# A change to a kernel

A Trainium2 kernel in Tile. Each change is traced through the code before it is run; then its result is given, and at the end why.

## The inputs

From the reference program:

~~~python
D_MODEL = 1024
BATCH = 1
SEQ = 1024
DEPTH = 1
GRID_W = 64
CTX_LEN = 256
CHUNK = 64
NORM_EPS = 1e-6
F_TINY = 1e-30
DN_HEADS = 4
DN_DK = 128
DN_DV = 128
DN_QK = DN_HEADS * DN_DK
DN_V = DN_HEADS * DN_DV
CONV_K = 3
HG_HEADS = 4
HG_DK = 128
HG_DV = 128
HG_K = HG_HEADS * HG_DK
HG_V = HG_HEADS * HG_DV
N_GROUPS = 4
EXPERTS_PER_GROUP = 8
N_EXPERTS = N_GROUPS * EXPERTS_PER_GROUP
TOP_K_IN_GROUP = 2
D_EXPERT = D_MODEL // 2
MOE_BLOCK = 128
IN_SIZES = (2 * DN_QK + DN_V, DN_V, 2 * DN_HEADS, 2 * DN_HEADS, HG_K, 2 * HG_K, HG_V, HG_V, 2 * D_MODEL)
IN_SPLITS = tuple(sum(IN_SIZES[:i + 1]) for i in range(len(IN_SIZES) - 1))
N_IN = sum(IN_SIZES)
kernel_name = 'hybrid_deltanet_hgrn2_hmoe_dit'
F32 = jnp.float32
~~~

The reference program's inputs, by name, type and shape:

~~~text
x: float32 [1, 1024, 1024]
c: float32 [1, 1024]
ctx: float32 [1, 256, 1024]
c_ctx: float32 [1024]
w_ada: float32 [1, 1024, 6144]
b_ada: float32 [1, 6144]
g_mix: float32 [1, 1024]
g_ffn: float32 [1, 1024]
g_final: float32 [1024]
w_in: float32 [1, 1024, 6672]
dn_conv: float32 [1, 3, 1536]
dn_a_log: float32 [1, 2, 4]
dn_dt_bias: float32 [1, 2, 4]
dn_norm_g: float32 [1, 128]
hg_lb_logits: float32 [1, 512]
hg_norm_g: float32 [1, 128]
w_br_dn: float32 [1, 512, 1024]
w_br_hg: float32 [1, 512, 1024]
w_out: float32 [1, 1024, 1024]
w_router_grp: float32 [1, 1024, 4]
b_router_grp: float32 [1, 4]
w_router_exp: float32 [1, 1024, 32]
b_router_exp: float32 [1, 32]
w_exp_gate: float32 [1, 32, 1024, 512]
w_exp_up: float32 [1, 32, 1024, 512]
w_exp_down: float32 [1, 32, 512, 1024]
~~~

## The kernel

This version passes the check below. Parts that the changes do not touch are left out, as marked.

~~~python
import math
from contextlib import ExitStack
import numpy as np
import concourse.bass as bass
import concourse.tile as tile
from concourse import mybir
from concourse.masks import make_identity
from concourse._compat import with_exitstack
F32 = mybir.dt.float32
F32R = mybir.dt.float32r
I32 = mybir.dt.int32
U32 = mybir.dt.uint32
AF = mybir.ActivationFunctionType
ALU = mybir.AluOpType
PSUM = bass.MemoryType.PSUM
DRAM = bass.MemoryType.DRAM
P = 128
D = 1024
KT = 8
NC = 256
NL = 1024
NT = NC + NL
NE = 32
H = 4
EPS = 1e-6
F_TINY = 1e-30
C_Q, C_K, C_V, C_Z, C_BA = 0, 512, 1024, 1536, 2048
C_HQ, C_HF, C_HI, C_HG, C_GD, C_GH = 2064, 2576, 3600, 4112, 4624, 5648
# ... lines 29 to 34 left out
        same = p // 64 == q // 64
# ... lines 36 to 56 left out
    at, arr, n = {}, [], 0
    for key, m in parts.items():
        m = np.broadcast_to(np.asarray(m, np.float32), (P, m.shape[1]))
        at[key] = (n, m.shape[1])
# ... lines 61 to 63 left out
MASK_AT, MASKS = _masks()
@with_exitstack
def trunk_kernel(ctx, tc, x, c, ctxt, c_ctx, w_ada, b_ada, g_mix, g_ffn, g_final, w_in, dn_conv,
# ... lines 67 to 70 left out
    def mm(o, l, r, st=True, sp=True, **kw):
        return nc.tensor.matmul(o, l, r, start=st, stop=sp, **kw)
    def act(o, i, f, **kw):
        return nc.scalar.activation(o, i, f, **kw)
    def tt(e, o, a, b, op):
        return e.tensor_tensor(o, a, b, op=op)
    V, G, S = nc.vector, nc.gpsimd, nc.scalar
    LOG_EXP, EXP_TANH = "natural_log_exp_and_others", "exp_and_others"
    def rsqrt(y, x, t):
        act(y, x, AF.Ln)
        act(y, y, AF.Exp, scale=-0.5)
        V.scalar_tensor_tensor(t, y, -0.5, y, op0=ALU.mult, op1=ALU.mult)
        tt(V, t, t, x, ALU.mult)
        V.scalar_tensor_tensor(y, t, 1.5, y, op0=ALU.add, op1=ALU.mult)
    def rsqrt_few(y, x):
        tt(G, y, x, mhalf[:, :x.shape[1]], ALU.pow)
    def table(name):
        tc.keep_in_program_order(S.preload_act_table_set(name))
    def pool(stack, name, bufs=1, side="left"):
        return stack.enter_context(tc.tile_pool(name=name, bufs=bufs, side=side, reuse_waits="tile"))
    cst = pool(ctx, "cst")
    ps = ctx.enter_context(tc.tile_pool(name="ps", bufs=6, space=PSUM))
    psp = ctx.enter_context(tc.tile_pool(name="psp", bufs=2, space=PSUM))
    dram = ctx.enter_context(tc.tile_pool(name="dram", bufs=1, space=DRAM))
    def bank(name, shape=None):
        t = ps.tile([P, 512], F32, tag="ps", name=name)
        return t
    HALF = [slice(0, 64), slice(64, 128)]
    QUAD = [slice(32 * r, 32 * r + 32) for r in range(4)]
    ident = cst.tile([P, P], F32, name="ident")
    make_identity(nc, ident)
    ones = cst.tile([P, P], F32, name="ones")
    V.memset(ones, 1.0)
    mhalf = cst.tile([P, H], F32, name="mhalf")
    V.memset(mhalf, -0.5)
    NM2 = 6 * P
    mk = cst.tile([P, MASKS.shape[1] - NM2], F32, name="mk")
    def bm(name, d):
        a, n = MASK_AT[name, d]
        return mk[:, a - NM2:a - NM2 + n]
    modT = cst.tile([P, 48, 2], F32, name="modT")
# ... lines 112 to 115 left out
    hT = [(hl.tile([P, KT, NL], F32R, name="hl%d" % i), hc.tile([P, KT, NC], F32R, name="hc%d" % i)) for i in range(2)]
    def h_at(i, k, s0, n):
        return hT[i][1][:, k, s0:s0 + n] if s0 < NC else hT[i][0][:, k, s0 - NC:s0 - NC + n]
    winv = w_in[0].rearrange("(k p) f -> p k f", p=P)
    def load_w(view, c0, n, nk=KT):
        raw = wp.tile([P, KT, P], F32, name="wraw", bufs=2)
        nc.sync.dma_start(raw[:, :nk, :n], view[:, :, c0:c0 + n])
        hi = wp.tile([P, KT, P], F32R, name="whi")
        act(hi[:, :nk, :n], raw[:, :nk, :n], AF.Copy)
        lo = wp.tile([P, KT, P], F32R, name="wlo")
        tt(V, lo[:, :nk, :n], raw[:, :nk, :n], hi[:, :nk, :n].bitcast(F32), ALU.subtract)
        return hi, lo
    G1 = cst.tile([P, KT, 2], F32, name="G1")
    wv = w_ada[0].rearrange("(k p) f -> p k f", p=P)
    with tc.tile_pool(name="pa", bufs=2, reuse_waits="tile") as pa:
        cr = pa.tile([16, P], F32, name="cr", bufs=1)
        nc.sync.dma_start(cr[0:8, :], c[0].rearrange("(r p) -> r p", p=P))
        nc.sync.dma_start(cr[8:16, :], c_ctx.rearrange("(r p) -> r p", p=P))
        def load_rows():
            rows = pa.tile([P, P], F32, name="rows", bufs=1)
            nc.sync.dma_start(rows[0:48, :], b_ada[0].rearrange("(r p) -> r p", p=P))
            nc.sync.dma_start(rows[48:56, :], g_mix[0].rearrange("(r p) -> r p", p=P))
            nc.sync.dma_start(rows[56:64, :], g_ffn[0].rearrange("(r p) -> r p", p=P))
            for t in range(3):
                nc.sync.dma_start(rows[64 + 12 * t:76 + 12 * t, :], dn_conv[0, t].rearrange("(r p) -> r p", p=P))
            nc.sync.dma_start(rows[100:104, :], hg_lb_logits[0].rearrange("(r p) -> r p", p=P))
            nc.sync.dma_start(rows[104:105, :], dn_norm_g)
            nc.sync.dma_start(rows[105:106, :], hg_norm_g)
            return rows
        xin, wada = [], {}
        first_w = []
        def load_x(n):
            for t in range(len(xin), len(xin) + n):
                xin.append(pa.tile([P, D], F32, name="xt", bufs=6))
                nc.sync.dma_start(xin[t], ctxt[0][t * P:(t + 1) * P, :] if t < 2 else x[0][(t - 2) * P:(t - 1) * P, :])
        def load_ada(q):
            wada[q] = pa.tile([P, KT, 256], F32, name="wada", bufs=3)
            nc.sync.dma_start(wada[q], wv[:, :, q * 256:(q + 1) * 256])
        load_x(6)
        load_ada(4)
        rows = load_rows()
        sil = pa.tile([P, KT, 32], F32, name="sil", bufs=1)
# ... lines 158 to 162 left out
        silc = cst.tile([P, KT], F32, name="silc")
        V.tensor_copy(silc, sil[:, :, 0])
        fold = pa.tile([P, 2], F32, name="fold", bufs=1)
        V.tensor_reduce(fold, ident.rearrange("p (j a) -> p a j", a=32)[:, 0:2], axis=mybir.AxisListType.X, op=ALU.add)
        rs = cst.tile([P, 2, 10], F32, name="rs")
        xn = pa.tile([P, KT, NT], F32, name="xn", bufs=1)
        junk = hT[0][1].rearrange("p k n -> p (k n)")
        for t in range(10):
# ... lines 171 to 178 left out
            dg = pa.tile([P, P], F32, name="dg")
# ... lines 180 to 192 left out
        cols = cst.tile([P, 106], F32, name="cols")
# ... lines 194 to 225 left out
    lb = cst.tile([P, H], F32, name="lb")
    oml = cst.tile([P, H], F32, name="oml")
# ... lines 228 to 235 left out
    def hv(t):
        return t.rearrange("p (h f) -> p h f", h=H)
    def bc(ap, n):
        return ap.unsqueeze(2).to_broadcast([ap.shape[0], ap.shape[1], n])
    def bh(ap, n=H):
        return ap.unsqueeze(1).to_broadcast([P, n, ap.shape[1]])
    def pair_of(t, d):
        return t if d == 0 else (1 - t if t < 2 else 11 - t)
    def scr(name, shape):
        return dram.tile(shape, F32, name=name)
# ... lines 246 to 265 left out
    FULL = [(0, 256), (256, 512), (768, 512)]
    LAT = FULL[1:]
    def proj_parts(w, n, groups, evac):
        hi, lo = w
        for s0, N in groups:
            pt = psp.tile([P, 512], F32, name="pj")
# ... lines 272 to 280 left out
    def stream(chunks):
        w = load_w(winv, chunks[0][0], P)
        for i, (c0, f) in enumerate(chunks):
            nxt = load_w(winv, chunks[i + 1][0], P) if i + 1 < len(chunks) else None
            yield from f(w)
            w = nxt
    def woven(work, count, fill, total):
        done = n = 0
        for _ in work:
            n += 1
            while done < total * n // count:
                next(fill, None)
                done += 1
        while done < total:
            next(fill, None)
            done += 1
        return n
    def to_tm(pool, src, dst, h, bufs=1, scale=None, name="tm"):
        tm = pool.tile([P, 10, P], F32, name=name, bufs=bufs)
        for g0, n in ((0, 4), (4, 4), (8, 2)):
            pt = bank("ptm")
            for j in range(n):
                a = (g0 + j) * P
                nc.tensor.transpose(pt[:, j * P:(j + 1) * P], src(a), ident)
                yield
            pv = pt[:, :n * P].rearrange("p (a b) -> p a b", b=P)
            if scale is None:
                V.tensor_copy(tm[:, g0:g0 + n, :], pv)
            else:
                tt(V, tm[:, g0:g0 + n, :], pv, bc(scale[:, g0:g0 + n], P), ALU.mult)
        nc.sync.dma_start(dst[:, h * P:(h + 1) * P].rearrange("(t p) f -> p t f", p=P), tm)
    zr = wk.tile([P, 1283], F32, name="cb")[:, :1280]
    G.memset(zr, 0.0)
# ... lines 314 to 316 left out
    def dn_chunk(kind, h):
# ... lines 318 to 320 left out
        cb = wk.tile([P, 1283], F32, name="cb")
        for z in (0, 257, 1282):
            G.memset(cb[:, z:z + 1], 0.0)
        def pos(s0):
            return 1 + s0 if s0 < NC else 2 + s0
# ... lines 326 to 328 left out
        def post():
            a = 258 if lat_only else 1
            cv = wk.tile([P, 1283], F32, name="cv")
# ... lines 332 to 336 left out
            if kind < 2:
                act(cb[:, a:1282], o, AF.Square)
                dst = d_kq[1 - kind]
                if kind == 1:
                    nc.scalar.dma_start(dst[:, h, 0:NC], cv[:, 1:1 + NC])
                nc.scalar.dma_start(dst[:, h, NC:NT], cv[:, 258:1282])
            yield
            if kind < 2:
# ... lines 345 to 349 left out
                for j in range(lat_only, 4):
                    N = FOURTHS[j][1]
# ... lines 352 to 360 left out
    gsc = cst.tile([P, 2, 8], F32, name="gsc")
# ... lines 362 to 364 left out
    bet = cst.tile([P, 10, 8], F32, name="bet")
    gg = cst.tile([P, 10, 8], F32, name="gg")
    eg = cst.tile([P, 10, 8], F32, name="eg")
    er = cst.tile([P, 10, 8], F32, name="er")
    egl = cst.tile([P, 10, 2, 8], F32, name="egl")
    rkq = cst.tile([P, 2, 10, H], F32, name="rkq")
    rk, rq = rkq[:, 0], rkq[:, 1]
    rki = cst.tile([P, 10, H], F32, name="rki")
    rq2 = cst.tile([P, 10, H], F32, name="rq2")
    br = cst.tile([P, 10, 8], F32, name="br")
    br2 = cst.tile([P, 10, 8], F32, name="br2")
    def gates():
        raw = wp.tile([P, KT, P], F32, name="wraw", bufs=2)
        nc.sync.dma_start(raw[:, :, :16], winv[:, :, C_BA:C_BA + 16])
        both = wp.tile([P, KT, P], F32R, name="whi")
        act(both[:, :, 0:16], raw[:, :, :16], AF.Copy)
        tt(V, both[:, :, 16:32], raw[:, :, :16], both[:, :, 0:16].bitcast(F32), ALU.subtract)
        bq = wk.tile([32, NT], F32, name="row", bufs=1)
        for s0, N in FULL:
            pt = psp.tile([P, 512], F32, name="pj")
# ... lines 385 to 391 left out
        pv = wk.tile([P, 10, 16], F32, name="cat", bufs=1)
        V.tensor_copy(pv, pb[:, :, 0:16])
        tt(V, pv, pv, pb[:, :, 16:32], ALU.add)
        aa = wk.tile([P, 10, 8], F32, name="aa", bufs=1)
        ab = wk.tile([P, 10, 8], F32, name="ab", bufs=1)
        tt(V, aa, pv[:, :, 8:16], gsc[:, 1, :].unsqueeze(1).to_broadcast([P, 10, 8]), ALU.add)
        V.tensor_scalar(bet, pv[:, :, 0:8], -80.0, None, op0=ALU.max)
        act(bet, bet, AF.Exp, scale=-1.0)
        act(ab, aa, AF.Abs)
        act(ab, ab, AF.Exp, scale=-1.0)
        V.tensor_scalar(bet, bet, 1.0, None, op0=ALU.add)
        V.reciprocal(bet, bet)
        act(ab, ab, AF.Ln, bias=1.0)
        V.scalar_tensor_tensor(aa, aa, 0.0, ab, op0=ALU.max, op1=ALU.add)
        V.scalar_tensor_tensor(gg, aa, -1.0, gsc[:, 0, :].unsqueeze(1).to_broadcast([P, 10, 8]),
                               op0=ALU.mult, op1=ALU.mult)
        m2 = wk.tile([P, NM2], F32, name="m2", bufs=1)
        nc.sync.dma_start(m2, masks[:, :NM2])
        def b2(name, d):
            a, n = MASK_AT[name, d]
            return m2[:, a:a + n]
# ... lines 413 to 423 left out
    def norms():
        sk = wk.tile([P, 2, 10, H], F32, name="sk", bufs=1)
# ... lines 426 to 432 left out
        V.tensor_scalar(sk, sk, EPS, None, op0=ALU.add)
        act(rkq, sk, AF.Ln)
        act(rkq, rkq, AF.Exp, scale=-0.5)
        t_ = wk.tile([P, 2, 10, H], F32, name="skt", bufs=1)
        V.scalar_tensor_tensor(t_, rkq, -0.5, rkq, op0=ALU.mult, op1=ALU.mult)
        tt(V, t_, t_, sk, ALU.mult)
        V.scalar_tensor_tensor(rkq, t_, 1.5, rkq, op0=ALU.add, op1=ALU.mult)
# ... lines 440 to 448 left out
        rw = wk.tile([32, NT], F32, name="row", bufs=1)[:16, :]
        cat = wk.tile([P, 10, 16], F32, name="cat", bufs=1)
# ... lines 451 to 459 left out
    def dn_gram(p):
        lat = p >= 2
        tk = slice(p * P, (p + 1) * P)
        kq = s1.tile([P, H, 2, P], F32, name="kq", bufs=1)
# ... lines 464 to 472 left out
        for d in range(2):
            h4 = slice(d * 4, d * 4 + 4)
            i = d * 10 + pair_of(p, d)
            gm = s1.tile([P, H, 64], F32, name="gm")
# ... lines 477 to 482 left out
            dt = s1.tile([P, H, 64], F32, name="dt")
            act(dt.rearrange("p h i -> p (h i)"), pd[:, :256], AF.Exp)
            nb = s1.tile([P, H, 64], F32, name="nb")
            tt(G, nb, bh(bm("nst", d)), bc(br2[:, p, h4], 64), ALU.mult)
            an = s1.tile([P, H, 64], F32, name="an")
# ... lines 488 to 491 left out
            if lat:
                lr = s1.tile([P, H, 64], F32, name="lr")
                tt(G, lr, bh(bm("le", d)), bc(rk[:, p, :], 64), ALU.mult)
                att = s1.tile([P, H, 64], F32, name="att")
# ... lines 496 to 498 left out
    def dn_solve(d, t0, n):
        M = sv.tile([P, 16, 16], F32, name="sm", bufs=2)
        if n < 4:
            G.memset(M, 0.0)
        rows_ = slice(d * 10 + t0, d * 10 + t0 + n)
        src = d_an[rows_].rearrange("t c h (b r) (e i) -> b e (t c h) r i", b=4, e=4)
        for b_ in range(4):
            nc.sync.dma_start(M[32 * b_:32 * b_ + 8 * n], src[b_, b_])
        yield
        T = sv.tile([P, 16, 16], F32, name="sT", bufs=2)
        V.memset(T, 0.0)
        V.memset(T.rearrange("p a b -> p (a b)")[:, 0:256:17], 1.0)
        for k in range(1, 16):
            j = 15 - k if d == 0 else k
            o = slice(j + 1, 16) if d == 0 else slice(0, j)
            pr = sv.tile([P, 15, 15], F32, name="sp")
            tt(V, pr[:, :k, :k], T[:, o, o].rearrange("p i c -> p c i"),
               M[:, j, o].unsqueeze(1).to_broadcast([P, k, k]), ALU.mult)
            V.tensor_reduce(T[:, j, o], pr[:, :k, :k], axis=mybir.AxisListType.X, op=ALU.add)
        TT = sv.tile([P, 16, 16], F32, name="sTT")
        V.tensor_copy(TT, T.rearrange("p a b -> p b a"))
        yield
        dst = d_xy[rows_].rearrange("t c h x (b r) i -> b x (t c h) r i", b=4)
        for b_ in range(4):
            o = slice(16 * (b_ % 2), 16 * (b_ % 2) + 16)
            for x_, t_ in enumerate((TT, T)):
                (nc.scalar if x_ else nc.sync).dma_start(dst[b_, x_, :, :, o], t_[32 * b_:32 * b_ + 8 * n])
        yield
    CB = 3
    def dn_prep(t, d, out_):
# ... lines 529 to 534 left out
        an = dn.tile([P, H, 64], F32, name="an2")
        xy = dn.tile([P, H, 2, 32], F32, name="xy")
# ... lines 537 to 540 left out
        kt = dn.tile([P, H, P], F32, name="kt")
        nc.sync.dma_start(kt, hv(d_kt[tk, :]))
        vt = dn.tile([P, H, P], F32, name="vt", bufs=1)
        nc.sync.dma_start(vt, hv(d_vt[tk, :]))
        bb = dn.tile([P, H, P], F32, name="bb", bufs=1)
        nc.sync.dma_start(bb, d_row[d * 8:d * 8 + 4, tk].unsqueeze(0).to_broadcast([P, H, P]))
        wq = dn.tile([P, H, 2, P], F32, name="wq", bufs=CB)
        if lat:
            x["att"] = dn.tile([P, H, 64], F32, name="att2", bufs=CB)
            nc.sync.dma_start(x["att"], d_att[i].rearrange("p (h i) -> p h i", h=H))
            eb = dn.tile([P, H, P], F32, name="eb", bufs=1)
            nc.sync.dma_start(eb, d_row[d * 8 + 4:d * 8 + 8, tk].unsqueeze(0).to_broadcast([P, H, P]))
            qf = dn.tile([P, H, P], F32, name="qf", bufs=1)
# ... lines 554 to 556 left out
        bl = dn.tile([P, H, 64], F32, name="bl")
# ... lines 558 to 565 left out
        q1 = dn.tile([P, H, 32], F32, name="q1")
# ... lines 567 to 577 left out
        x11 = dn.tile([P, H, 32], F32, name="x11")
# ... lines 579 to 588 left out
        q2 = dn.tile([P, H, 32], F32, name="q2")
# ... lines 590 to 598 left out
        x["ke"] = dn.tile([P, H, P], F32, name="ke", bufs=CB)
# ... lines 600 to 610 left out
        x["u"] = dn.tile([P, H, P], F32, name="u", bufs=CB)
# ... lines 612 to 615 left out
        x["wq"] = wq
        out_.append(x)
        yield
    def dn_step(x, cc):
# ... lines 620 to 622 left out
        u = x["u"]
        if s is not None:
            pw = bank("pws")
            for h in range(H):
                if x["lat"]:
                    mm(hv(pw)[:, h, :], x["wq"][:, h, cc, :], s[:, h, :], h == 0, False, skip_group_check=True)
                else:
                    mm(hv(pw)[cs, h, :], x["wq"][:, h, cc, cs], s[:, h, :])
# ... lines 631 to 635 left out
        sn = dn.tile([P, H, P], F32, name="s%d" % d)
# ... lines 637 to 641 left out
        if x["lat"]:
            for h in range(H):
                mm(hv(pw)[qs, h, :], x["att"][cs, h, :], u[cs, h, :], False, h == H - 1, skip_group_check=True)
            o = dn.tile([P, 512], F32, name="o")
            act(o[qs], pw[qs, :], AF.Copy)
# ... lines 647 to 650 left out
    def cm(t, s0):
        if s0 < NC:
            return t[:, s0:NC]
        r0 = (s0 - NC) // 64
        return t[:, NC:].rearrange("p (c r) -> p r c", r=16)[:, r0:r0 + 8, :]
    def rm(pt, s0):
        return pt if s0 < NC else pt.rearrange("p (r c) -> p r c", c=64)
    def hg_f_chunk(d, h):
        def f(w):
            sg = hk.tile([P, NT], F32, name="sg", bufs=1)
            kk = hk.tile([P, 10, P], F32, name="kk").rearrange("p a b -> p (a b)")
            def evac(pt, s0, N):
                act(cm(sg, s0), rm(pt, s0), AF.Sigmoid)
                act(cm(kk, s0), rm(pt, s0), AF.Sigmoid, scale=-1.0)
            yield from proj_parts(w, P, FULL, evac)
            V.tensor_scalar(sg, sg, oml[:, h:h + 1], lb[:, h:h + 1], op0=ALU.mult, op1=ALU.add)
            V.tensor_scalar(sg, sg, F_TINY, None, op0=ALU.max)
            V.tensor_scalar(kk, kk, oml[:, h:h + 1], None, op0=ALU.mult)
            nc.sync.dma_start(d_hf[d, :, h, :], sg)
            nc.sync.dma_start(d_hk[d, :, h, :], kk)
        return C_HF + d * 512 + h * P, f
    def hg_q_chunk(h):
        def f(w):
            kk = hk.tile([P, 10, P], F32, name="kk").rearrange("p a b -> p (a b)")
            yield from proj_parts(w, P, LAT, lambda pt, s0, N: act(cm(kk, s0), rm(pt, s0), AF.Silu))
            nc.scalar.dma_start(d_hq[:, h, NC:NT], kk[:, NC:])
        return C_HQ + h * P, f
    def hg_v_chunk(h):
        def f(w):
            kk = hk.tile([P, 10, P], F32, name="kk").rearrange("p a b -> p (a b)")
            yield from proj_parts(w, P, FULL, lambda pt, s0, N: act(cm(kk, s0), rm(pt, s0), AF.Copy))
            yield from to_tm(hk, lambda t: kk[:, t:t + P], d_hv, h, 2, name="kk")
        return C_HI + h * P, f
    def gate_chunk(c0, silu, dst):
        def evac(pt, s0, N):
            t = gt.tile([P, 512], F32, name="gev")
            act(t, pt, AF.Tanh, scale=0.5)
            if silu:
                V.scalar_tensor_tensor(t, t, 1.0, pt, op0=ALU.add, op1=ALU.mult)
            (nc.sync if silu else nc.scalar).dma_start(dst[:, s0 - NC:s0 - NC + N], t)
        return c0, lambda w: proj_parts(w, P, LAT, evac)
    def ada2(f0):
        raw = am.tile([P, KT, P], F32, name="araw")
        nc.sync.dma_start(raw, wv[:, :, f0 * P:(f0 + 1) * P])
        tt(G, raw, raw, bc(silc, P), ALU.mult)
        acc = am.tile([P, P], F32, name="acc")
        V.tensor_reduce(acc, raw.rearrange("p k f -> p f k"), axis=mybir.AxisListType.X, op=ALU.add)
        pm = bank("pma")
        mm(pm[:, 0:1], acc, ones[:, 0:1])
        tt(V, modT[:, f0, 0:1], pm[:, 0:1], cols[:, f0:f0 + 1], ALU.add)
    def hg_prep(t, d, out_):
# ... lines 702 to 706 left out
        def fl(t_):
            return t_.rearrange("p h f -> p (h f)")
        f = hg.tile([P, H, P], F32, name="f")
        nc.sync.dma_start(f, d_hf[d, :, :, tk])
        ke = hg.tile([P, H, P], F32, name="k")
        nc.sync.dma_start(ke, d_hk[d, :, :, tk])
        if lat:
            q = hg.tile([P, H, P], F32, name="q")
            nc.sync.dma_start(q, d_hq[:, :, tk])
            qe = hg.tile([P, H, P], F32, name="qe")
            tt(G, qe, q, f, ALU.mult)
            x["qe"] = qe
            att = hg.tile([P, H, 64], F32, name="att2")
            x["att"] = aw[d]
        x["v"] = hg.tile([P, H, P], F32, name="v")
        nc.sync.dma_start(x["v"], hv(d_hv[tk, :]))
        tots = hg.tile([P, 512], F32, name="tots")
        tot, o = fl(f), 0
        def half(t_, a, b):
            return fl(t_).rearrange("p (n a i) -> p n a i", a=2, i=b)[:, :, a, :]
# ... lines 727 to 762 left out
        x["kt"] = hg.tile([P, H, P], F32, name="kt2")
        S.copy(fl(x["kt"]), pt)
        out_.append(x)
        yield
    def hg_step(xs):
        lat = xs[0]["lat"]
        ss = [st.get(("h", d)) for d in range(2)]
        if lat:
            for x in xs:
                x["po"] = bank("po")
                for h in range(H):
                    mm(hv(x["po"])[:, h, :], x["att"][:, h, :], x["v"][:, h, :], h == 0, False, skip_group_check=True)
        yield
        if lat:
            for x, s in zip(xs, ss):
                for h in range(H):
                    mm(hv(x["po"])[:, h, :], x["qe"][:, h, :], s[:, h, :], False, h == H - 1, skip_group_check=True)
        yield
        psus = [bank("psu") for x in xs]
        for x, psu in zip(xs, psus):
            for h in range(H):
                mm(hv(psu)[:, h, :], x["kt"][:, h, :], x["v"][:, h, :])
        for d, (x, s, psu) in enumerate(zip(xs, ss, psus)):
            sn = hg.tile([P, H, P], F32, name="hs%d" % d)
# ... lines 787 to 792 left out
            if lat:
                o = hg.tile([P, 512], F32, name="ho")
                act(o, x["po"], AF.Copy)
                c0 = (x["p"] - 2) * 8
                nc.scalar.dma_start(d_o[1, d].rearrange("(r c) f -> c r f", c=64)[c0:c0 + 8], o)
            yield
    FOURTHS = [(0, 2 * P), (NC, 3 * P), (NC + 3 * P, 3 * P), (NC + 6 * P, 2 * P)]
    pick = wk.tile([P, 8, 32], F32, name="pick", bufs=1)
    V.memset(pick, 0.0)
    V.memset(pick.rearrange("p a b -> p (a b)")[:, 0:256:33], 1.0)
    sums = wk.tile([P, 3 * P], F32, name="sums", bufs=1)
    V.memset(sums, 0.0)
    am_stack = ctx.enter_context(ExitStack())
    am = pool(am_stack, "am", 3)
    todo, first, post = [], [], iter(())
    for kind, h in [(kind, h) for kind in (1, 0, 2) for h in range(H)]:
        parts, count, after = dn_chunk(kind, h)
        for i, _ in enumerate(parts):
            if i == 0 or i > count // 2:
                next(post, None)
        for _ in post:
            pass
        post = after
        next(post)
        if (kind, h) == (1, 0):
            gates()
        if (kind, h) == (2, 0):
            am_stack.close()
            norms()
            s1 = pool(wk_stack, "s1", 2)
            todo = [lambda p=p: dn_gram(p) for p in (0, 1, 2, 3, 9, 8, 4, 5, 6, 7)]
            first = [dn_solve(d, 0, 4) for d in range(2)]
            todo[6:6] = [lambda: [next(g) for g in first]]
            todo[8:8] = [lambda: [next(g) for g in first]]
            todo[10:10] = [lambda: [next(g) for g in first]]
        if kind == 2:
            for _ in range(4 if h == 3 else 3):
                todo.pop(0)()
    for _ in post:
        pass
    wk_stack.close()
    dn_stack = ctx.enter_context(ExitStack())
    dn = pool(dn_stack, "dn", 2)
    yd = [[dn.tile([P, H, 64], F32, name="y%d%d" % (d, k), bufs=1) for k in range(2)] for d in range(2)]
# ... lines 837 to 841 left out
    FILL = 48 * H + 72 * 3 * H
    units = [(t, d) for t in range(10) for d in range(2)]
    def in_turn(*gens):
        gens = list(gens)
        while gens:
            for g in list(gens):
                if next(g, gens) is gens:
                    gens.remove(g)
                else:
                    yield
    def steps(x, d):
        for cc in range(2):
            yield from dn_step(x, cc if d == 0 else 1 - cc)
# ... lines 855 to 857 left out
        for _ in dn_prep(*u, ready):
            pass
    for i, (t, d) in enumerate(units):
        work = [steps(ready.pop(0), d)]
        if i + 2 < len(units):
            work.append(dn_prep(*units[i + 2], ready))
        for j in ((0, 1), (0,), (0, 1), (1, 2, 3), (2,), (2, 3), (3,))[i] if i < 7 else ():
            next(rest[j])
        woven(in_turn(*work), 10 if len(work) == 2 else 4, fill, FILL * (i + 1) // 20 - FILL * i // 20)
    for _ in fill:
        pass
    dn_stack.close()
    sv_stack.close()
    hk_stack.close()
    c_stack.close()
    def o_tile(b, t):
        ts_ = slice(t * P, (t + 1) * P)
        zt = od.tile([P, H, P], F32, name="zt")
        nc.sync.dma_start(zt, d_z[:, 4 * b:4 * b + 4, ts_])
        o = od.tile([P, 2, 512], F32, name="ot")
        nc.sync.dma_start(o, d_o[b, :, ts_, :].rearrange("a t f -> t a f"))
        o0 = o[:, 0, :]
        tt(G, o0, o0, o[:, 1, :], ALU.add)
        sq = o[:, 1, :]
        act(sq, o0, AF.Square)
        ms = od.tile([P, 3, H], F32, name="ms")
        V.tensor_reduce(ms[:, 0], hv(sq), axis=mybir.AxisListType.X, op=ALU.add)
        if b == 0:
            tt(V, ms[:, 0], ms[:, 0], rq2[:, 2 + t, :], ALU.mult)
# ... lines 887 to 891 left out
        def turn():
            pt = bank("pt")
            for h in range(H):
                nc.tensor.transpose(pt[:, h * P:(h + 1) * P], o0[:, h * P:(h + 1) * P], ident)
            V.scalar_tensor_tensor(hv(sq), hv(pt), cols[:, 104 + b:105 + b], zt, op0=ALU.mult, op1=ALU.mult)
            act(oT[b][:, 0, :, ts_], hv(sq), AF.Copy)
            tt(V, oT[b][:, 1, :, ts_], hv(sq), oT[b][:, 0, :, ts_].bitcast(F32), ALU.subtract)
        return turn
    lg = pool(ctx, "lg").tile([P, 8, 36], F32, name="lg")
    rt = pool(ctx, "rt")
    big_a = pool(ctx, "big_a")
    oT = [big_a.tile([P, 2, H, NL], F32R, name="big_a"), None]
    table(EXP_TANH)
    hg_stack = ctx.enter_context(ExitStack())
    od = pool(hg_stack, "od", 2)
    gt = pool(hg_stack, "gt", 2)
    hg = pool(hg_stack, "hg", 2)
    fill = [gate_chunk((C_Z if j < 4 else C_HG) + j % 4 * P, True, d_z[:, j, :]) for j in range(8)]
    fill += [gate_chunk(C_GD + j * P, False, d_g[:, j, :]) for j in range(16)]
    fill = stream(fill)
    nx = [hg.tile([P, H, P], F32, name="nx%d" % d, bufs=1) for d in range(2)]
    aw = [hg.tile([P, H, P], F32, name="aw%d" % d, bufs=1) for d in range(2)]
    for t in nx + aw:
        G.memset(t, 0.0)
    def hg_tile(t):
        xs = []
        preps = [hg_prep(t, d, xs) for d in range(2)]
        while sum(next(g, preps) is not preps for g in preps):
            yield
        yield from hg_step(xs)
        if t >= 2:
            turn = o_tile(0, t - 2)
            yield
            yield
            turn()
            yield
# ... lines 928 to 932 left out
    for _ in fill:
        pass
    hg_stack.close()
    def load_br(i, raw, hi, lo):
        b, m = divmod(i, 8)
        nc.sync.dma_start(raw, (w_br_dn, w_br_hg)[b][0].rearrange("(k p) f -> p k f", p=P)[:, :, m * P:m * P + P])
        act(hi, raw, AF.Copy)
        tt(V, lo, raw, hi.bitcast(F32), ALU.subtract)
        return hi, lo
    wos = [load_br(i, wp.tile([P, KT, P], F32, name="wraw", bufs=2)[:, :H], wp.tile([P, KT, P], F32R, name="whi")[:, :H],
                   wp.tile([P, KT, P], F32R, name="wlo")[:, :H]) for i in range(2)]
    l_stack.close()
    w_stack.close()
    table(LOG_EXP)
    d_row2 = scr("d_row2", [32, P])
    d_xn = scr("d_xn", [NL, D])
    d_y = scr("d_y", [NL, D])
    d_base = scr("d_base", [P, 1])
    big_b = pool(ctx, "big_b")
    oT[1] = big_b.tile([P, 2, H, NL], F32R, name="big_b")
    m_stack = ctx.enter_context(ExitStack())
    h_stack = ctx.enter_context(ExitStack())
    mc = [pool(h_stack, "mc0", 1, "right"), pool(m_stack, "mc1")]
    mb = pool(m_stack, "mb")
    wo_ = pool(m_stack, "wo", 2)
    mod2b = mb.tile([P, D], F32, name="mod2b")
    g2b = mb.tile([P, D], F32, name="g2b")
    mod3b = mb.tile([P, D], F32, name="mod3b")
    mgh = [mc[g].tile([P, KT, 512], F32R, name="mgh") for g in range(2)]
    mrows = mc[1].tile([P, 512], F32, name="part", bufs=8)[:32, :P]
    mcat = mb.tile([P, 32], F32, name="mcat")
# ... lines 964 to 975 left out
    wr = mb.tile([P, KT, 36], F32, name="wr")
    nc.scalar.dma_start(wr[:, :, 0:4], w_router_grp[0].rearrange("(k p) f -> p k f", p=P))
    nc.scalar.dma_start(wr[:, :, 4:36], w_router_exp[0].rearrange("(k p) f -> p k f", p=P))
    brt = mb.tile([P, 36], F32, name="brt")
    nc.scalar.dma_start(brt[:, 0:4], b_router_grp.to_broadcast([P, 4]))
    nc.scalar.dma_start(brt[:, 4:36], b_router_exp.to_broadcast([P, 32]))
    part = [[mc[g].tile([P, 512], F32, name="part", bufs=8) for g in range(2)] for m in range(8)]
    mgl = [[], []]
    def logit_parts():
        pm = bank("pmw")
        for k in range(KT):
            mm(pm[:, :36], modT[:, 24 + k, 0:1].to_broadcast([P, P]), wr[:, k, :], k == 0, k == KT - 1)
        tt(V, brt, brt, pm[:, :36], ALU.add)
        tt(V, wr, wr, mcat[:, 16:24].unsqueeze(2).to_broadcast([P, KT, 36]), ALU.mult)
    a_stack = ctx.enter_context(ExitStack())
    ma = pool(a_stack, "ma", 2)
    o_stack = ctx.enter_context(ExitStack())
    od = pool(o_stack, "od2", 3)
    turn_at = {3: 0, 5: 1, 7: 2, 8: 3, 10: 4, 11: 5, 13: 6, 14: 7}
    turns = [o_tile(1, t) for t in range(3)]
    wo = []
    def part_wo(g, k):
        if k == 0:
            wo.append((big_a, big_b)[g].tile([P, 2, KT, 512], F32R, name=("big_a", "big_b")[g]))
        raw = wo_.tile([P, 2, 512], F32, name="wraw")
        nc.sync.dma_start(raw, wov[:, k:k + 2, g * 512:g * 512 + 512])
        act(wo[g][:, 0, k:k + 2, :], raw, AF.Copy)
        tt(V, wo[g][:, 1, k:k + 2, :], raw, wo[g][:, 0, k:k + 2, :].bitcast(F32), ALU.subtract)
    def low_parts(m, sums):
        for g in range(2):
            mgl[g].append(mc[g].tile([P, 512], F32R, name="part", bufs=8))
            tt(G, mgl[g][m], sums[g], mgh[g][:, m, :].bitcast(F32), ALU.subtract)
    wov = w_out[0].rearrange("(k p) f -> p k f", p=P)
    sums = []
    for i in range(16):
        b, m = divmod(i, 8)
        hi, lo = wos[i]
        if i == 8:
            o_stack.close()
            mt = pool(a_stack, "mt", 4)
        if i < 14:
            wos.append(load_br(i + 2, ma.tile([P, H, P], F32, name="braw"),
                               ma.tile([P, H, P], F32R, name="bhi", bufs=3), ma.tile([P, H, P], F32R, name="blo", bufs=3)))
        for g in range(2):
            gs = slice(g * 512, g * 512 + 512)
            gd = ma.tile([P, 512], F32, name="gd")
# ... lines 1022 to 1028 left out
            if b == 0:
                V.scalar_tensor_tensor(part[m][g], gd, 1.0, pb, op0=ALU.add, op1=ALU.mult)
                t = turn_at.get(2 * m + g)
                if t is not None:
                    turns[t]()
                    if t + 3 < 8:
                        turns.append(o_tile(1, t + 3))
            else:
                tmp = mt.tile([P, 512], F32, name="btmp")
                V.scalar_tensor_tensor(tmp, gd, 1.0, pb, op0=ALU.add, op1=ALU.mult)
                tt(V, tmp, tmp, part[m][g], ALU.add)
                act(mgh[g][:, m, :], tmp, AF.Copy)
                sums.append(tmp)
                if g == 0 and m:
                    low_parts(m - 1, sums[-3:-1])
# ... lines 1044 to 1047 left out
    low_parts(7, sums[-2:])
    a_stack.close()
    mo = pool(m_stack, "mo", 2)
    x1s = mo.tile([P, 4, 512], F32, name="x1s", bufs=1)
    ss = mo.tile([P, 3, 8], F32, name="ss", bufs=1)
    AX = mybir.AxisListType.X
    tok = bm("tok", 0)
    def small(name, shape, dt=F32):
        return rt.tile([P] + shape, dt, name=name)
    def b3(ap, n):
        return ap.unsqueeze(2).to_broadcast([P, ap.shape[1], n])
    place = small("place", [2, 8])
    key = small("key", [2, 8])
# ... lines 1061 to 1065 left out
    tabled = []
    tb = small("tb", [NE])
    tbi = small("tbi", [NE], I32)
    ptab = psp.tile([P, 512], F32, name="pj")
    def choose(a, n):
        ts = slice(a, a + n)
        def tmp(name, shape):
            return mo.tile([P, 4] + shape, F32, name=name, bufs=1)[:, :n]
        def red(name, src, op=ALU.max):
            t = tmp(name, [1])[:, :, 0]
            V.tensor_reduce(t, src, axis=AX, op=op)
            return t
        def one_hot(w, src, mx, m):
            tt(V, w, src, b3(mx, m), ALU.is_equal)
            tt(V, w, w, bm("desc%d" % m, 0).unsqueeze(1).to_broadcast([P, n, m]), ALU.mult)
            tt(V, w, w, b3(red("wm", w), m), ALU.is_equal)
        def g8(t):
            return t.rearrange("p t (g e) -> p t g e", e=8)
        def b8(t):
            return t.unsqueeze(3).to_broadcast([P, n, 4, 8])
# ... lines 1086 to 1098 left out
        oh = mo.tile([P, 2, 4, NE], F32, name="oh", bufs=1)[:, :, :n]
# ... lines 1100 to 1115 left out
        V.tensor_scalar(den, e2, 1.0, None, op0=ALU.add)
# ... lines 1117 to 1119 left out
        wv_ = mo.tile([P, 2, 4, 2, NE], F32, name="wv", bufs=1)[:, :, :n]
# ... lines 1121 to 1127 left out
        pk = mo.tile([P, 2, 4, NE], F32, name="pk", bufs=1)[:, :, :n]
        tt(V, pk, oh, rank.unsqueeze(1).to_broadcast([P, 2, n, NE]), ALU.mult)
        V.tensor_reduce(place[:, :, ts], pk, axis=AX, op=ALU.add)
        rr = wo_.tile([P, KT, P], F32, name="wraw").rearrange("p (k t) f -> p k t f", k=2)[:, :, :n]
        for k in range(2):
# ... lines 1133 to 1139 left out
        tt(G, pk, oh, bm("e1024", 0).unsqueeze(1).unsqueeze(1).to_broadcast([P, 2, n, NE]), ALU.mult)
        V.tensor_reduce(key[:, :, ts], pk, axis=AX, op=ALU.add)
        tt(G, key[:, :, ts], key[:, :, ts], place[:, :, ts], ALU.add)
        if a + n == 8:
            V.tensor_scalar(tbi, ptab[:, 0:NE], 2048.0, None, op0=ALU.add)
            tabled.append(V.tensor_copy(tb, ptab[:, NE:2 * NE]))
    routes = []
    for q, (g, t) in enumerate([(g, t) for h, g in ((0, 0), (0, 1), (1, 1), (1, 0)) for t in range(4 * h, 4 * h + 4)]):
# ... lines 1148 to 1153 left out
        xr = mo.tile([P, 512], F32, name="xr", bufs=3)
        nc.sync.dma_start(xr, x[0][ts_, gs])
        po = bank("pout")
        i = 0
        for a_, j, k in [(a_, j, k) for ks in (range(KT - 1), (KT - 1,)) for a_, j in ((0, 0), (0, 1), (1, 0)) for k in ks]:
            mm(po, (mgh[t // 4][:, k, tc_], mgl[t // 4][k][:, tc_])[a_], wo[g][:, j, k, :], i == 0, i == 23)
            i += 1
            if i == 14 and routes:
                next(routes[-1])
        if routes:
            next(routes[-1])
        if q == 8:
            pick = choose(0, 4)
        if 8 <= q <= 12:
            next(pick, None)
        x1 = xr if last else x1s[:, t % 4, :]
        tt(V, po, po, mod2b[:, gs], ALU.mult)
        tt(V, x1, po, xr, ALU.add)
        nc.sync.dma_start(d_y[ts_, gs], x1)
        act(bank("sq"), x1, AF.Square, accum_out=ss[:, g, t:t + 1])
        if last:
            xt = mo.tile([P, D], F32, name="xt")
            sr = ss[:, 2, t:t + 1]
            tt(V, sr, ss[:, 0, t:t + 1], ss[:, 1, t:t + 1], ALU.add)
            V.tensor_scalar(sr, sr, 1.0 / D, EPS, op0=ALU.mult, op1=ALU.add)
            rsqrt_few(sr, sr)
            for j in range(2):
                js = slice(j * 512, j * 512 + 512)
                V.scalar_tensor_tensor(xt[:, js], x1 if j == g else x1s[:, t % 4, :], sr, g2b[:, js],
                                       op0=ALU.mult, op1=ALU.mult)
                tt(G, xt[:, js], xt[:, js], mod3b[:, js], ALU.add)
            nc.sync.dma_start(d_xn[ts_, :], xt)
        def route(g=g, t=t, x1=x1, last=last):
            h2 = mo.tile([P, 4, P], F32, name="h2")
# ... lines 1188 to 1193 left out
            for q in range(4):
                mm(pl[:, :36], h2[:, q, :], wr[:, 4 * g + q, :], q == 0, q == 3)
            if not last:
                S.copy(lg[:, t, :], pl[:, :36])
            else:
                tt(V, lg[:, t, :], lg[:, t, :], pl[:, :36], ALU.add)
                V.scalar_tensor_tensor(lg[:, t, :], lg[:, t, :], ss[:, 2, t:t + 1], brt, op0=ALU.mult, op1=ALU.add)
            yield
        routes.append(route())
        if q == 7:
            h_stack.close()
            spare = pool(h_stack, "more0", 1, "right")
            more = spare.tile([P, 4, 2048], F32, name="more0")
        if q == 11:
            more_b = big_b.tile([P, 4, 2048], F32, name="big_b")
    more_a = big_a.tile([P, 4, 2048], F32, name="big_a")
    pick = choose(4, 3)
    next(pick, None)
    next(routes[-1])
    next(routes[-1])
    rest = choose(7, 1)
    next(pick, None)
    next(rest)
    next(pick, None)
    for _ in rest:
        pass
    m_stack.close()
    more_r = pool(ctx, "raws").tile([P, 4, 2048], F32, name="raws")
    slots = [m[:, i] for m in (more, more_b, more_a, more_r) for i in range(4)]
    fc = pool(ctx, "fc")
    mod5b = fc.tile([P, D], F32, name="mod5b")
    nc.scalar.dma_start(mod5b.rearrange("p (k f) -> p k f", f=P),
                        d_row2[24:32, :].unsqueeze(0).to_broadcast([P, KT, P]))
    def late(name, shape):
        return fc.tile([P] + shape, F32, name=name)
# ... lines 1229 to 1231 left out
    ob = late("ob", [NE])
    V.tensor_reduce(ob, cmp_, axis=AX, op=ALU.add)
    inc = late("inc", [NE])
    V.tensor_tensor_scan(inc, ones[:, :NE], ob, 0.0, op0=ALU.mult, op1=ALU.add)
    pcol_ = bm("tok", 0)[:, 0:1]
    le = late("le", [NE])
    V.tensor_scalar(le, inc, pcol_, None, op0=ALU.is_le)
    ov = late("ov", [3])
    V.tensor_reduce(ov[:, 0:1], le, axis=AX, op=ALU.add)
    tt(V, le, le, ob, ALU.mult)
    V.tensor_reduce(ov[:, 1:2], le, axis=AX, op=ALU.add)
    V.tensor_scalar(ov[:, 0:1], ov[:, 0:1], float(NE - 1), None, op0=ALU.min)
    tt(V, ov[:, 2:3], pcol_, ov[:, 1:2], ALU.subtract)
# ... lines 1245 to 1248 left out
    ovi = fc.tile([1, 2, P], I32, name="ovi")
    for i in range(2):
        po_ = bank("pov")
        nc.tensor.transpose(po_[:1, :P], ov[:, i:i + 1], ident)
        V.tensor_copy(ovi[:, i, :], po_[:1, :P])
    me_stack = ctx.enter_context(ExitStack())
    me = pool(me_stack, "me", 2)
    def row_tile(pool_, i):
        t = pool_.tile([P, D], F32, name="xg%d" % i, bufs=1)
        G.memset(t, 0.0)
        return t
    xgs = [row_tile(me, i) for i in range(2)]
    n_raw = [0]
    def split(raw_src):
        i = n_raw[0]
        n_raw[0] += 1
        raw = slots[i if i < 16 else 4 + (i - 16) % 8]
        if i == 12:
            G.tensor_copy(raw[:, 0:1], tb[:, 0:1])
        nc.sync.dma_start(raw.rearrange("p (k f) -> p k f", f=raw_src.shape[-1]), raw_src)
        for a in (slice(0, 1024), slice(1024, 2048)):
            hi = me.tile([P, 1024], F32R, name="ehi", bufs=4)
            act(hi, raw[:, a], AF.Copy)
            lo = me.tile([P, 1024], F32R, name="elo", bufs=4)
            tt(V, lo, raw[:, a], hi.bitcast(F32), ALU.subtract)
            yield hi, lo
    def tr_split(src, n, name):
        pool_ = me if n == KT else lp
        th = pool_.tile([P, n, P], F32R, name=name + "h", bufs=n // 4)
        tl = pool_.tile([P, n, P], F32R, name=name + "l", bufs=n // 4)
        for g in range(n // 4):
            pt = bank("pt")
            for j in range(4):
                k = 4 * g + j
                nc.tensor.transpose(pt[:, j * P:(j + 1) * P], src[:, k * P:(k + 1) * P], ident)
            sl = slice(4 * g, 4 * g + 4)
            act(th[:, sl, :].rearrange("p a b -> p (a b)"), pt, AF.Copy)
            tt(V, tl[:, sl, :].rearrange("p a b -> p (a b)"), pt,
               th[:, sl, :].bitcast(F32).rearrange("p a b -> p (a b)"), ALU.subtract)
        return th, tl
    def expert(xg, wg, wu, wd, gather, gate, scatter):
        xg = xgs[xg]
        gather(xg)
        yield
        xh, xl = tr_split(xg, KT, "x")
        pgu = []
        for j, w in enumerate((wg, wu)):
            pg = bank("pg")
            pgu.append(pg)
            i = 0
            wv_ = w.rearrange("(k p) f -> p k f", p=P)
            for cc in range(2):
                for half, (hi, lo) in enumerate(split(wv_[:, 4 * cc:4 * cc + 4, :])):
                    for a_, b_ in ((xh, hi), (xl, hi), (xh, lo)):
                        for k in range(2):
                            mm(pg, a_[:, 4 * cc + 2 * half + k, :], b_[:, k * 512:(k + 1) * 512], i == 0, i == 23)
                            i += 1
                if j == 0:
                    yield
        yield
        hh = lp.tile([P, 512], F32, name="hh", bufs=1)
        act(hh, pgu[0], AF.Silu)
        tt(V, hh, hh, pgu[1], ALU.mult)
        th, tl = tr_split(hh, 4, "t")
        yo = lp.tile([P, D], F32, name="yo", bufs=3)
        po = [psp.tile([P, 512], F32, name="pj") for _ in range(2)]
        wv_ = wd.rearrange("(k p) f -> p k f", p=P)
        n = [0, 0]
        for cc in range(2):
            for k, (hi, lo) in enumerate(split(wv_[:, 2 * cc:2 * cc + 2, :])):
                for a_, b_ in ((th, hi), (tl, hi), (th, lo)):
                    for g in range(2):
                        mm(po[g], a_[:, 2 * cc + k, :], b_[:, g * 512:g * 512 + 512], n[g] == 0, n[g] == 11)
                        n[g] += 1
        yield
        for g in range(2):
            gs = slice(g * 512, g * 512 + 512)
            act(yo[:, gs], po[g], AF.Copy, scale=gate)
            tt(G, yo[:, gs], yo[:, gs], mod5b[:, gs], ALU.mult)
        scatter(yo)
        yield
    def gather_by(idx):
        return lambda xg: nc.gpsimd.indirect_dma_start(
            out=xg, out_offset=None, in_=d_xn[:, :], in_offset=bass.IndirectOffsetOnAxis(ap=idx, axis=0),
            bounds_check=NL - 1, oob_is_err=False)
    def scatter_by(idx):
        return lambda yo: nc.gpsimd.indirect_dma_start(
            out=d_y[:, :], out_offset=bass.IndirectOffsetOnAxis(ap=idx, axis=0), in_=yo, in_offset=None,
            bounds_check=NL - 1, oob_is_err=False, compute_op=ALU.add)
    def routed(e):
        return expert(e % 3, w_exp_gate[0, e], w_exp_up[0, e], w_exp_down[0, e],
               gather_by(tbi[:, e:e + 1]), tb[:, e:e + 1], scatter_by(tbi[:, e:e + 1]))
    runs = [routed(e) for e in range(NE)]
    with tc.issue_after(tabled[0].ins):
        for i in range(2):
            next(runs[i])
        for _ in range(3):
            next(runs[0])
    h_stack.close()
    lp = pool(h_stack, "lp", 1, "right")
    xgs.append(row_tile(lp, 2))
    gfb = lp.tile([P, D], F32, name="gfb")
    nc.scalar.dma_start(gfb, g_final.unsqueeze(0).to_broadcast([P, D]))
    next(runs[2])
    for e in range(NE):
        if e + 3 < NE:
            next(runs[e + 3])
        order = (e + 1, e, e + 1, e, e + 1)
        for i in order:
            if i < NE:
                next(runs[i])
    nb_ = nc.values_load(ovi[0:1, 1, 0:1], min_val=0, max_val=16)
    with tc.For_i(0, nb_, 1) as i:
        ei = nc.sync.value_load(ovi[0:1, 0, bass.ds(i, 1)], min_val=0, max_val=NE - 1)
        base = me.tile([P, 1], F32, name="base")
        nc.sync.dma_start(base, d_base[bass.ds(i, 1)].to_broadcast([P, 1]))
        kb = me.tile([P, 16], F32, name="kb")
        V.tensor_scalar(kb, key.rearrange("p k t -> p (k t)"), base, None, op0=ALU.subtract)
        pt = bank("ptov")
        for j in range(4):
            rr = lp.tile([P, 4, P], F32, name="rr", bufs=1)
# ... lines 1370 to 1373 left out
        to = me.tile([P, 1], F32, name="to")
        V.tensor_copy(to, pt[:, 1:2])
        toi = me.tile([P, 1], I32, name="toi")
        V.tensor_scalar(toi, pt[:, 0:1], 2048.0, None, op0=ALU.add)
        def at(w):
            return w[0][bass.ds(ei, 1)].rearrange("a k f -> (a k) f")
        for _ in expert(0, at(w_exp_gate), at(w_exp_up), at(w_exp_down),
                        gather_by(toi), to, scatter_by(toi)):
            pass
    me_stack.close()
    fp = pool(ctx, "fp", 8)
    xs = []
    for t in range(8):
        xs.append(fp.tile([P, D], F32, name="fx"))
        nc.sync.dma_start(xs[t], d_y[t * P:(t + 1) * P, :])
    for t in range(8):
        sr = fp.tile([P, 1], F32, name="fs")
        sq = fp.tile([P, D], F32, name="fq", bufs=2)
        act(sq, xs[t], AF.Square, accum_out=sr)
        V.tensor_scalar(sr, sr, 1.0 / D, EPS, op0=ALU.mult, op1=ALU.add)
        rsqrt_few(sr, sr)
        V.scalar_tensor_tensor(xs[t], xs[t], sr, gfb, op0=ALU.mult, op1=ALU.mult)
        nc.sync.dma_start(out[0][t * P:(t + 1) * P, :], xs[t])
_INS = ['x', 'c', 'ctx', 'c_ctx', 'w_ada', 'b_ada', 'g_mix', 'g_ffn', 'g_final', 'w_in', 'dn_conv',
        'dn_a_log', 'dn_dt_bias', 'dn_norm_g', 'hg_lb_logits', 'hg_norm_g', 'w_br_dn', 'w_br_hg', 'w_out',
        'w_router_grp', 'b_router_grp', 'w_router_exp', 'b_router_exp', 'w_exp_gate', 'w_exp_up', 'w_exp_down', 'masks']
_OUTS = [((1, 1024, 1024), 'float32')]
def kernel(**inputs):
    import concourse.bacc as _bacc
    import concourse.tile as _tile
    from concourse import mybir as _mybir
    from concourse.bass_utils import run_bass_kernel_spmd as _run
    nc = _bacc.Bacc("TRN2", target_bir_lowering=False, num_devices=1)
    arrays, args = {}, []
    for name in _INS:
        a = MASKS if name == "masks" else np.ascontiguousarray(inputs[name])
        arrays[f"in_{name}_dram"] = a
        args.append(nc.dram_tensor(f"in_{name}_dram", a.shape, _mybir.dt.from_np(a.dtype), kind="ExternalInput").ap())
    for i, (shape, dtype) in enumerate(_OUTS):
        dt = _mybir.dt.from_np(np.dtype(dtype))
        args.append(nc.dram_tensor(f"out_{i}_dram", shape, dt, kind="ExternalOutput").ap())
# ... lines 1415 to 1419 left out
~~~

## The check

Each version is built for the chip and then run in the instruction-level simulator with its race detector on. The run must end, and the outputs must be finite and agree with the reference within bounds. A version can fail by a data race, a semaphore race, a deadlock, NaN or inf, wrong values, a read of memory that it has not written, or a refusal by the build. The simulator fills memory that was never written with NaN and refuses most reads of bytes that still belong to an earlier tile. Tile gives a tile its slot at its first write; tiles of one tag take their slots in the order in which the code first writes them, while other ready work may be reordered; a deadlock over slots is found when the kernel is built. The race detector takes semaphore waits and drains, with what follows from them, as order. Queue order serves between TensorE's matmuls and transposes, except in the row-tile case below; on another engine it does not order a compute instruction's write after an earlier compute instruction's read, whatever the distance. It also counts as data races, when nothing orders them, two engines on one PSUM bank and 32-partition quadrant, reads included; two matmuls from different row tiles of one tiling mode into one bank and quadrant; and two Pool instructions in which different Q7 cores both read or both write the same 16 partitions, the cores being counted from each operand's start partition. A wait on an engine's compute instruction covers its earlier compute instructions. Most reads of SBUF or PSUM bytes last written under another tensor's name are refused, padding included.

## Change 1, to the kernel above

~~~diff
--- before.py
+++ after.py
@@ -1258,11 +1258,15 @@
         G.memset(t, 0.0)
         return t
     xgs = [row_tile(me, i) for i in range(2)]
+    order_ = list(range(16))
+    for i in range(16, 6 * NE + 6):
+        order_.append(order_[i - max(8, 12 - (i - 16) // 10)])
+    unused = [i for i in range(4, 16) if i not in order_[6 * NE - 24:]]
     n_raw = [0]
     def split(raw_src):
         i = n_raw[0]
         n_raw[0] += 1
-        raw = slots[i if i < 16 else 4 + (i - 16) % 8]
+        raw = slots[order_[i]]
         if i == 12:
             G.tensor_copy(raw[:, 0:1], tb[:, 0:1])
         nc.sync.dma_start(raw.rearrange("p (k f) -> p k f", f=raw_src.shape[-1]), raw_src)
@@ -1286,7 +1290,7 @@
             tt(V, tl[:, sl, :].rearrange("p a b -> p (a b)"), pt,
                th[:, sl, :].bitcast(F32).rearrange("p a b -> p (a b)"), ALU.subtract)
         return th, tl
-    def expert(xg, wg, wu, wd, gather, gate, scatter):
+    def expert(xg, wg, wu, wd, gather, gate, scatter, late_=False):
         xg = xgs[xg]
         gather(xg)
         yield
@@ -1311,7 +1315,7 @@
         tt(V, hh, hh, pgu[1], ALU.mult)
         th, tl = tr_split(hh, 4, "t")
         yo = lp.tile([P, D], F32, name="yo", bufs=3)
-        po = [psp.tile([P, 512], F32, name="pj") for _ in range(2)]
+        po = [bank("po") if late_ else psp.tile([P, 512], F32, name="pj") for _ in range(2)]
         wv_ = wd.rearrange("(k p) f -> p k f", p=P)
         n = [0, 0]
         for cc in range(2):
@@ -1327,17 +1331,23 @@
             tt(G, yo[:, gs], yo[:, gs], mod5b[:, gs], ALU.mult)
         scatter(yo)
         yield
-    def gather_by(idx):
+    def gather_by(idx, rows=d_xn):
         return lambda xg: nc.gpsimd.indirect_dma_start(
-            out=xg, out_offset=None, in_=d_xn[:, :], in_offset=bass.IndirectOffsetOnAxis(ap=idx, axis=0),
+            out=xg, out_offset=None, in_=rows[:, :], in_offset=bass.IndirectOffsetOnAxis(ap=idx, axis=0),
             bounds_check=NL - 1, oob_is_err=False)
     def scatter_by(idx):
         return lambda yo: nc.gpsimd.indirect_dma_start(
             out=d_y[:, :], out_offset=bass.IndirectOffsetOnAxis(ap=idx, axis=0), in_=yo, in_offset=None,
             bounds_check=NL - 1, oob_is_err=False, compute_op=ALU.add)
+    def last_rows(yo):
+        tt(V, xgs[0], xgs[0], yo, ALU.add)
+        normed(xgs[0], xgs[0], sr[:, 8:9])
+        nc.gpsimd.indirect_dma_start(
+            out=out[0], out_offset=bass.IndirectOffsetOnAxis(ap=tbi[:, NE - 1:NE], axis=0), in_=xgs[0], in_offset=None,
+            bounds_check=NL - 1, oob_is_err=False)
     def routed(e):
         return expert(e % 3, w_exp_gate[0, e], w_exp_up[0, e], w_exp_down[0, e],
-               gather_by(tbi[:, e:e + 1]), tb[:, e:e + 1], scatter_by(tbi[:, e:e + 1]))
+               gather_by(tbi[:, e:e + 1]), tb[:, e:e + 1], scatter_by(tbi[:, e:e + 1]) if e < NE - 1 else last_rows, e == NE - 1)
     runs = [routed(e) for e in range(NE)]
     with tc.issue_after(tabled[0].ins):
         for i in range(2):
@@ -1353,10 +1363,8 @@
     for e in range(NE):
         if e + 3 < NE:
             next(runs[e + 3])
-        order = (e + 1, e, e + 1, e, e + 1)
-        for i in order:
-            if i < NE:
-                next(runs[i])
+        for i in (e + 1, e, e + 1, e, e + 1) if e + 1 < NE else (e,):
+            next(runs[i])
     nb_ = nc.values_load(ovi[0:1, 1, 0:1], min_val=0, max_val=16)
     with tc.For_i(0, nb_, 1) as i:
         ei = nc.sync.value_load(ovi[0:1, 0, bass.ds(i, 1)], min_val=0, max_val=NE - 1)
@@ -1380,20 +1388,21 @@
         for _ in expert(0, at(w_exp_gate), at(w_exp_up), at(w_exp_down),
                         gather_by(toi), to, scatter_by(toi)):
             pass
-    me_stack.close()
-    fp = pool(ctx, "fp", 8)
-    xs = []
-    for t in range(8):
-        xs.append(fp.tile([P, D], F32, name="fx"))
-        nc.sync.dma_start(xs[t], d_y[t * P:(t + 1) * P, :])
-    for t in range(8):
-        sr = fp.tile([P, 1], F32, name="fs")
-        sq = fp.tile([P, D], F32, name="fq", bufs=2)
-        act(sq, xs[t], AF.Square, accum_out=sr)
+    def normed(dst, src, sr):
+        act(xgs[2], src, AF.Square, accum_out=sr)
         V.tensor_scalar(sr, sr, 1.0 / D, EPS, op0=ALU.mult, op1=ALU.add)
         rsqrt_few(sr, sr)
-        V.scalar_tensor_tensor(xs[t], xs[t], sr, gfb, op0=ALU.mult, op1=ALU.mult)
+        V.scalar_tensor_tensor(dst, src, sr, gfb, op0=ALU.mult, op1=ALU.mult)
+    xs = [slots[i][:, j:j + D] for i in unused[:4] for j in (0, D)]
+    sr = lp.tile([P, 9], F32, name="sr")
+    for t in range(8):
+        nc.sync.dma_start(xs[t], d_y[t * P:(t + 1) * P, :])
+    G.memset(xgs[0], 0.0)
+    gather_by(tbi[:, NE - 1:NE], d_y)(xgs[0])
+    for t in range(8):
+        normed(xs[t], xs[t], sr[:, t:t + 1])
         nc.sync.dma_start(out[0][t * P:(t + 1) * P, :], xs[t])
+    next(runs[NE - 1])
 _INS = ['x', 'c', 'ctx', 'c_ctx', 'w_ada', 'b_ada', 'g_mix', 'g_ffn', 'g_final', 'w_in', 'dn_conv',
         'dn_a_log', 'dn_dt_bias', 'dn_norm_g', 'hg_lb_logits', 'hg_norm_g', 'w_br_dn', 'w_br_hg', 'w_out',
         'w_router_grp', 'b_router_grp', 'w_router_exp', 'b_router_exp', 'w_exp_gate', 'w_exp_up', 'w_exp_down', 'masks']
~~~

### Trace

1. The diff, in order.
 - `order_` (198 entries) and `unused` are new Python lists; `split` takes `slots[order_[i]]`.
 - `expert` gains `late_`; with it `po` comes from `bank("po")` (pool `ps`, 6 banks) instead of `psp` tag `pj`.
 - `gather_by` gains `rows`.
 - `last_rows` is new: add, `normed`, plain indirect scatter into `out[0]`.
 - `routed(31)` uses `last_rows` and `late_=True`.
 - For e = 31 the main loop advances `runs[31]` once instead of twice.
 - `me_stack.close()` and pool `fp` go; `normed` writes its squares to `xgs[2]`; `xs` lies in unused slots; `sr` is a `[P, 9]` tile of `lp`.
 - `xgs[0]` is cleared and refilled from `d_y`; `next(runs[NE - 1])` comes last.

2. Does `order_` stay in range? An expert calls `split` for gate cc 0, 1, up cc 0, 1, down cc 0, 1: 6 calls. 32 experts make 192 and the loop body, traced once, makes 6 more: i = 0..197, and the length is 6*32+6 = 198. It fits.

3. Values of `order_`.
 - 16..25, lag 12: slots 4..13.
 - 26..35, lag 11: `order_[15..24]` = 15, 4, ..., 12.
 - 36..45, lag 10: the same ten.
 - 46..55, lag 9: `order_[37..46]` = 4..12, 4.
 - 56.., lag 8: `order_[48..55]` = 6, 7, 8, 9, 10, 11, 12, 4, repeating to 197.
 The slice from 168 holds exactly these eight, so `unused` = [5, 13, 14, 15]. Four slots of 2048 floats, two halves each, give the eight `xs` of `[P, 1024]`.

4. Can a slot of the closed pool `more0` (slots 0..3) be touched later? The prologue runs four steps of `runs[0]`: gather, gate cc 0, gate cc 1, both up pieces. That uses i = 0..3, before `h_stack.close()`. From 16 on no entry is below 4. At i = 12 the slot is still 12, so the `G.tensor_copy` line is unmoved.

5. Are the bytes of `xs` owned and written? Slot 5 belongs to `more_b` (pool `big_b`), slots 13..15 to `more_r` (pool `raws`), both on `ctx` and open. Each `xs[t]` is filled by `nc.sync.dma_start(xs[t], d_y[...])` before `normed` reads it. The earlier readers of slot 5 (last at i = 47) are ACT and Vector splits through the same tile, so the write-after-read is visible to the dependency tracking.

6. Steps of `runs[31]`. The yields are gather, gate cc 0, gate cc 1, up, down matmuls, scatter. The gather is at e = 28; e = 30 gives three; e = 31 gives the fifth. The PSUM result is then complete, and the last `next` runs the evacuation and `last_rows`. There is no StopIteration, as a sixth yield exists.

7. Can holding two `ps` banks across the loop deadlock? Four of six banks remain. The body takes `ptov`, two `pt`, two `pg`, one `pt`: six first writes. `ptov` is released after `to` and `toi`; each `pt` after its ACT and Vector reads; the `pg` pair after `hh`. At most `ptov`, `pg`, `pg` and one `pt` are wanted together, and no release among them depends on the held pair. Slots come from a free pool, not a fixed ring, so the held banks are skipped. The body's `po` uses both `pj` buffers, which expert 31 no longer holds. No cycle.

8. `yo` of expert 31 is created before the loop but first written after it. A slot is given at first write, so the body's `yo` takes its slot first, in write order. Three buffers suffice.

9. Is a bank shared by two engines? Each held bank is read only by `act(yo[:, gs], po[g], AF.Copy, scale=gate)` after its 12 matmuls, with `start` at 0 and `stop` at 11. Pool multiplies in SBUF only, so no Pool operand is in PSUM.

10. Space. `lp` printed: xg2 4096, gfb 4096, hh 2048, th and tl 4096, yo 12288, rr 2048, which is 28672 bytes. `sr` adds 36 before padding. `more0` held 32768 on the same side with `me` already open, so there is room; lines 1370 to 1373 are unseen. `fp` is gone and `me` was already there.

11. Names. `normed` and the tile `sr` are bound before the final `next`, when `last_rows` first looks them up. `sr` in `normed` is a parameter. `out=out[0]` evaluates the kernel argument, offset 0, shape [1024, 1024].

12. Value path. After the loop `d_y` holds everything but expert 31's first block. `G.memset(xgs[0], 0.0)` and the gather fetch those rows by `tbi[:, 31:32]`. `yo` has the same row-to-partition map and already includes gate and `mod5b`. The sum is normalised and scattered. Overflow rows of expert 31 went through the loop into `d_y`. Out-of-bound rows hold 0 plus a finite `yo`; EPS keeps the power finite, and the bounds check skips them. The plain scatter needs unique rows: a token is listed once per expert (the lines of `choose` are partly left out).

13. Does expert 31 read the wrong rows buffer? 31 % 3 = 1, so its input was `xgs[1]`; the loop uses `xgs[0]`, finished by its transposes before the memset. `xgs[2]` was last read for e = 29. Afterwards it is only written by ACT and read by nobody, so the only write-after-read there is the first ACT write behind the transposes of expert 29.

14. `normed`: `accum_out=sr[:, t:t+1]` overwrites, as `sr` was fresh in the old tail too. `rsqrt_few` takes `[P, 1]` with `mhalf[:, :1]`. Among the `normed` calls, reusing `xgs[2]` gives ACT-to-ACT write-after-write only.

15. Is the scatter into `out[0]` ordered after the eight `nc.sync` writes of `out[0]`? The data chain alone does not do it: `xgs[0]` and `sr[:, 8:9]` are disjoint from `xs`, and nothing else waits for those DMAs. The Trainium skill's DMA page says two DMAs are ordered only by a wait on the first one's completion semaphore. Here that wait must come from dependency tracking on the tensor `out`. Both accesses name the same tensor with overlapping ranges, the plain ones coming first in code order, a write-after-write the framework undertakes to synchronise. It is the first such pair on a kernel argument; every other rewritten DRAM buffer comes from the `dram` pool. No printed line shows argument tensors being excluded.

16. Is the `d_y` gather ordered after the scatters in the loop? `d_y` is a `dram` pool tile, and the old tail's reads relied on the same edge. Removing `me_stack.close()` only removes slot-release waits for `fp`; its tiles no longer exist, and exit closes `me` before the older left-side pools.

17. Weighing. Indices, slot lifetimes, bank counts, space and the value path close. The riskiest access is the indirect write of `out[0]` over rows just written by SP DMAs; it closes by tracked write-after-write on one tensor. If tracking left argument tensors out, it would be a data race. The expected result is a pass.

Verdict before the run: it passes the check (chance of passing: 77 in 100).

### Result

The version deadlocked.

~~~text
DeadlockException: Deadlock detected!
Tile ptov_19121 (needed by I-19096, BassTileLoopBlock from kernel.py::1369) is waiting for a slot of tag 'ps' of pool 'ps' (bufs=6); only 2 of that tag's slots are held (by po_19038, po_19039), but this control-flow block can't start until as many are free as its body uses.
If the tiles on a line above must be live at the same time, raise bufs= for their tag or give some of them another tag.
  line 1424, in kernel: with _tile.TileContext(nc) as tc:
~~~

## Trying a fix

The message says that the loop block of the overflow experts needs tag `ps` slots (6 buffers) while two `po` tiles are held, and that the block starts only when as many slots are free as its body uses. It gives no body count; the printed body writes six `ps` tiles: `ptov`, two `pt`, two `pg`, and a `pt` for `hh`. Four free slots cannot serve. Expert 31 fills `bank("po")` before the loop, but the shortened `(e,)` leaves its evacuation to the last `next`, after the loop. Block and release wait for each other, since the evacuation first writes expert 31's `yo`, which comes after the body's `yo` in write order; step 7 counted banks live together instead. The repair here empties PSUM before the loop and keeps only the final add after it. Returning `po` to `pj` without moving the evacuation would starve the body there. A result in `yo` occupies one of three buffers, and the body uses one.

~~~diff
--- before.py
+++ after.py
@@ -1316,5 +1316,5 @@
         th, tl = tr_split(hh, 4, "t")
         yo = lp.tile([P, D], F32, name="yo", bufs=3)
-        po = [bank("po") if late_ else psp.tile([P, 512], F32, name="pj") for _ in range(2)]
+        po = [psp.tile([P, 512], F32, name="pj") for _ in range(2)]
         wv_ = wd.rearrange("(k p) f -> p k f", p=P)
         n = [0, 0]
@@ -1330,4 +1330,6 @@
             act(yo[:, gs], po[g], AF.Copy, scale=gate)
             tt(G, yo[:, gs], yo[:, gs], mod5b[:, gs], ALU.mult)
+        if late_:
+            yield
         scatter(yo)
         yield
@@ -1364,5 +1366,5 @@
         if e + 3 < NE:
             next(runs[e + 3])
-        for i in (e + 1, e, e + 1, e, e + 1) if e + 1 < NE else (e,):
+        for i in (e + 1, e, e + 1, e, e + 1) if e + 1 < NE else (e, e):
             next(runs[i])
     nb_ = nc.values_load(ovi[0:1, 1, 0:1], min_val=0, max_val=16)
~~~

Expert 31 now finishes its matmuls and both evacuations before the loop, so no PSUM tile of `ps` or `pj` lives across it. Only its `yo` does, leaving two of three slots for the body's one. The extra yield makes seven steps: gather, five further steps before the loop, and `last_rows` at the end. No space is added. The remaining risk is a fault that the build hid, chiefly the ordering of the scatter into `out[0]` after the plain writes. Chance of passing: 80 in 100.

The patched version passed the check.

The pass confirms that clearing expert 31's banks before the loop ends the deadlock; it was not run on a chip. The patch cures the fault, giving up the late evacuation and separate `ps` banks. One phrase overstates, "only the final add": `last_rows` also normalises and scatters. No hunk was tested alone.

## Why change 1 failed

The rule, taken from the message: a control-flow block is admitted as a whole, once its tags have the free slots that its body uses, and no release inside it comes before that. Before the change, two steps at e = 31 carried `runs[31]` through its evacuation and scatter ahead of `tc.For_i`, so no accumulator was live when the block was due to start.

On a chip. The build stops while the instructions are being ordered, so no program exists and nothing reaches a chip.

The trace in hindsight. Step 7 asked the right question and listed the six first writes that are printed; lines 1370 to 1373 of the body are left out. It then let them be taken one by one as releases inside the body came. "At most `ptov`, `pg`, `pg` and one `pt` are wanted together" treats the loop as straight-line code. That the block may start with four banks free was assumed, not checked. Step 17 repeats the error where it says that the bank counts close.

Step 6 rightly placed the matmuls before the loop and the evacuation after it, and step 7 rightly took from that two banks held across the loop. The slot sequence in step 3 and the 28672 bytes in step 10 recount correctly. The doubt of step 15, which it closed, concerns code that the patched version keeps, and that version passed.

To carry over. When a change leaves a pool tile written before a control-flow block, such as a dynamic loop, not used in its body, and last used after it, subtract the slots so held from the tag's `bufs` and compare with every slot of that tag that the body uses, not with a peak that relies on releases inside the body.
